# A change to a kernel

A Trainium2 kernel in Tile. Each change is traced through the code before it is run; then its result is given, and at the end why.

## The inputs

From the reference program:

~~~python
D_MODEL = 1024
BATCH = 1
SEQ = 256
DEPTH = 1
DA_HEAD_DIM = 128
DA_HEADS = D_MODEL // (2 * DA_HEAD_DIM)
SW_HEAD_DIM = 64
SW_HEADS = D_MODEL // SW_HEAD_DIM
SW_KV_HEADS = SW_HEADS // 8
WINDOW = 128
Q_BLOCK = 128
N_EXPERTS = 32
TOP_K = 4
D_FF = D_MODEL
SWIGLU_LIMIT = 7.0
SWIGLU_ALPHA = 1.702
MOE_BLOCK = 256
LN_EPS = 1e-5
DEEPNORM_ALPHA = (2.0 * DEPTH) ** 0.25
DEEPNORM_BETA = (8.0 * DEPTH) ** -0.25
NEG_INF = -1e30
DA_QK_COLS = DA_HEADS * 2 * DA_HEAD_DIM
DA_V_COLS = DA_HEADS * 2 * DA_HEAD_DIM
SW_Q_COLS = SW_HEADS * SW_HEAD_DIM
SW_KV_COLS = SW_KV_HEADS * SW_HEAD_DIM
D_IN = 2 * DA_QK_COLS + DA_V_COLS + SW_Q_COLS + 2 * SW_KV_COLS + 2 * D_MODEL
kernel_name = 'hybrid_diffattn_swa_moe_deepnorm'
_drawn_inputs = setup_inputs
def setup_inputs(seed: int = 0) -> dict:
    key = jax.random.key(seed)
    ks = jax.random.split(key, 14)
    f32 = jnp.float32
    x = jax.random.normal(ks[0], (BATCH, SEQ, D_MODEL), f32)
    col_scale = jnp.concatenate([
        jnp.ones((2 * DA_QK_COLS,), f32),
        jnp.full((DA_V_COLS,), DEEPNORM_BETA, f32),
        jnp.ones((SW_Q_COLS + SW_KV_COLS,), f32),
        jnp.full((SW_KV_COLS,), DEEPNORM_BETA, f32),
        jnp.ones((2 * D_MODEL,), f32)])
    w_in = jax.random.normal(ks[1], (DEPTH, D_MODEL, D_IN), f32) * (D_MODEL ** -0.5) * col_scale
    w_o = jax.random.normal(ks[2], (DEPTH, D_MODEL, D_MODEL), f32) * (D_MODEL ** -0.5) * DEEPNORM_BETA
    lambda_qk = jax.random.normal(ks[3], (DEPTH, 4, DA_HEAD_DIM), f32) * 0.1
    subln_g = 1.0 + 0.02 * jax.random.normal(ks[4], (DEPTH, 2 * DA_HEAD_DIM), f32)
    sinks = 0.5 * jax.random.normal(ks[5], (DEPTH, SW_HEADS), f32)
    ln_g = 1.0 + 0.02 * jax.random.normal(ks[6], (DEPTH, 2, D_MODEL), f32)
    ln_b = 0.02 * jax.random.normal(ks[7], (DEPTH, 2, D_MODEL), f32)
    w_router = jax.random.normal(ks[8], (DEPTH, D_MODEL, N_EXPERTS), f32) * (D_MODEL ** -0.5)
    b_router = 0.01 * jax.random.normal(ks[9], (DEPTH, N_EXPERTS), f32)
    w_up = jax.random.normal(ks[10], (DEPTH, N_EXPERTS, D_MODEL, 2 * D_FF), f32) * (D_MODEL ** -0.5) * DEEPNORM_BETA
    b_up = 0.01 * jax.random.normal(ks[11], (DEPTH, N_EXPERTS, 2 * D_FF), f32)
    w_down = jax.random.normal(ks[12], (DEPTH, N_EXPERTS, D_FF, D_MODEL), f32) * (D_FF ** -0.5) * DEEPNORM_BETA
    b_down = 0.01 * jax.random.normal(ks[13], (DEPTH, N_EXPERTS, D_MODEL), f32)
    return {'x': x, 'w_in': w_in, 'w_o': w_o, 'lambda_qk': lambda_qk, 'subln_g': subln_g,
            'sinks': sinks, 'ln_g': ln_g, 'ln_b': ln_b, 'w_router': w_router, 'b_router': b_router,
            'w_up': w_up, 'b_up': b_up, 'w_down': w_down, 'b_down': b_down}
def setup_inputs(seed=0):
    import zlib
    import numpy as np
    out = dict(_drawn_inputs(seed))
    spreads = {}
    factors = {'subln_g': 22.805, 'sinks': 37.13, 'b_router': 7.803, 'b_up': 26.671, 'b_down': 8.0}
    for name, (base, spread) in spreads.items():
        noise = np.random.default_rng([zlib.crc32(name.encode()), seed]).standard_normal(out[name].shape)
        drawn = base * np.exp(spread * noise) if base else spread * noise
        out[name] = jnp.asarray(drawn.astype(out[name].dtype))
    for name, factor in factors.items():
        out[name] = (out[name] * factor).astype(out[name].dtype)
    return out
~~~

## The kernel

This version passes the check below. Parts that the changes do not touch are left out, as marked.

~~~python
import math
from contextlib import ExitStack
import concourse.bass as bass
import concourse.tile as tile
from concourse import mybir
from concourse._compat import with_exitstack
from concourse.masks import make_identity
F32 = mybir.dt.float32
F32R = mybir.dt.float32r
BF = mybir.dt.bfloat16
I32 = mybir.dt.int32
U32 = mybir.dt.uint32
AF = mybir.ActivationFunctionType
OP = mybir.AluOpType
AX = mybir.AxisListType
PSUM = bass.MemoryType.PSUM
# ... lines 17 to 20 left out
NOT_HERE = 1000.0
def _rows(src, p, offset, row, n):
    return bass.AP(tensor=src.tensor, offset=src.offset + offset, ap=[[row, p], [1, n]])
@with_exitstack
def tile_hybrid(ctx, tc, x, w_in, w_o, lambda_qk, subln_g, sinks, ln_g, ln_b,
                w_router, b_router, w_up, b_up, w_down, b_down, out):
    nc = tc.nc
    D = 1024
    NE = 32
    S = 64
    Q = 32
    NX = (256 - S) // Q
    keep = ctx.enter_context(tc.tile_pool(name="keep", bufs=1, side="left"))
    slots_a = ctx.enter_context(tc.tile_pool(name="slots_a", bufs=1, side="left"))
    ctx.enter_context(tc.manual_schedule())
    def pool(stack, name, side="right", **kw):
        return stack.enter_context(tc.tile_pool(name=name, bufs=1, side=side, reuse_waits="tile", **kw))
    ident = keep.tile([128, 128], F32, name="ident")
    make_identity(nc, ident)
    iota_s = keep.tile([128, S], F32, name="iota_s")
    nc.gpsimd.iota(iota_s, pattern=[[1, S]], base=-int(NOT_HERE), channel_multiplier=0,
                   allow_small_or_imprecise_dtypes=True)
    iota_e = keep.tile([128, NE], F32, name="iota_e")
    nc.gpsimd.iota(iota_e, pattern=[[1, NE]], base=0, channel_multiplier=0, allow_small_or_imprecise_dtypes=True)
    mhalf = keep.tile([128, 8], F32, name="mhalf")
    nc.gpsimd.memset(mhalf, -0.5)
    ones = keep.tile([128, 128], BF, name="ones")
    nc.gpsimd.memset(ones, 1.0)
    bits = keep.tile([1, NE], F32, name="bits")
    tri = keep.tile([128, 128], BF, name="tri")
    hs = keep.tile([128, 2, 3, 8, 128], BF, name="hs")
    rankp = keep.tile([128, 2, NE], F32, name="rankp")
    gmat = keep.tile([128, 2, NE], F32, name="gmat")
    over = keep.tile([1, 5], I32, name="over")
    extra = keep.tile([1, NE], I32, name="extra")
    top = keep.tile([128, 2, 8], F32, name="top")
    idx = keep.tile([128, 2, 8], U32, name="idx")
# ... lines 58 to 63 stand in the diff
    first = [slots_a.tile([128, 8, D], F32, name=f"w{k}") for k in range(3)]
    ring = [first[1], None, first[2], first[0], None]
    def load(k, parts=None, n=None):
        e, i = divmod(k, 3)
        if e >= NE:
            return
        n = n or (4 if k > 3 * NE - 8 else 2)
        c = 8192 // n
        src = (w_up, e * D * 2048 + i * 8192, 16384) if i < 2 else (w_down, e * D * D, 8192)
        for part in parts or range(n):
            if k == 3 * NE - 1:
                ch, jh = divmod(part, 2)
                cs = slice(ch * 512, (ch + 1) * 512)
                nc.sync.dma_start(out=ring[k % 5][:, 4 * jh:4 * jh + 4, cs],
                                  in_=w_down[0, e].rearrange("(p j) c -> p j c", j=8)[:, 4 * jh:4 * jh + 4, cs])
            else:
                nc.sync.dma_start(out=ring[k % 5].rearrange("p j c -> p (j c)")[:, part * c:(part + 1) * c],
                                  in_=_rows(src[0], 128, src[1] + part * c, src[2], c))
    def weights(e):
        u = [ring[(3 * e + i) % 5].rearrange("p (j a) c -> p j (a c)", a=2) for i in range(2)]
        return u[0], u[1], ring[(3 * e + 2) % 5]
# ... lines 85 to 88 left out
    pp = hpsum.enter_context(tc.tile_pool(name="pp", bufs=2, side="left", space=PSUM, reuse_waits="tile"))
    ps = sc_x.enter_context(tc.tile_pool(name="ps", bufs=4, side="right", space=PSUM, reuse_waits="tile"))
    xn = wk.tile([128, 2, D], F32, name="xn", tag="bigK")
    for tt in range(2):
        for q in range(2):
            cs = slice(q * 512, (q + 1) * 512)
            nc.sync.dma_start(out=xn[:, tt, cs], in_=x[0, tt * 128:(tt + 1) * 128, cs])
# ... lines 96 to 107 left out
    nc.sync.dma_start(out=lq, in_=_rows(lambda_qk, 128, 0, 0, 512).rearrange("p (a b) -> p a b", a=4))
    sub = wk.tile([128, 256], F32, name="sub")
    nc.sync.dma_start(out=sub, in_=_rows(subln_g, 128, 0, 0, 256))
    sink = wk.tile([128, 16], F32, name="sink")
    nc.sync.dma_start(out=sink, in_=_rows(sinks, 128, 0, 0, 16))
# ... lines 113 to 119 left out
    nc.sync.dma_start(out=br, in_=_rows(b_router, 128, 0, 0, NE))
    fold = hp.tile([128, NE], F32, name="fold")
    dist = wk.tile([128, 256], F32, name="dist")
    nc.gpsimd.iota(dist, pattern=[[-1, 256]], base=128, channel_multiplier=1, allow_small_or_imprecise_dtypes=True)
    far = wa.tile([128, 256], F32, name="far", tag="a", bufs=2)
    distw = wk.tile([128, 256], F32, name="distw")
    nc.vector.tensor_scalar(far, dist, 0.0, BIG, op0=OP.is_lt, op1=OP.mult)
    nc.vector.tensor_scalar(distw, dist, 128.0, BIG, op0=OP.is_ge, op1=OP.mult)
# ... lines 128 to 130 left out
    def cut(src, shape, by):
        hi = hp.tile(shape, F32R, name="hi", bufs=2)
        lo = hp.tile(shape, F32R, name="lo", bufs=2)
        nc.scalar.copy(hi, src)
        by.tensor_sub(lo, src, hi)
        return hi, lo
    def src_of(w, kind, g, by):
        if kind == "t":
            return cut(w[:, :, g * 128:(g + 1) * 128], [128, 8, 128], by)
        ch, jq = g // 4, g % 4
        return cut(w[:, 2 * jq:2 * jq + 2, ch * 512:(ch + 1) * 512], [128, 2, 512], by)
# ... lines 142 to 146 left out
    def add(w, kind, groups, by):
# ... lines 148 to 158 left out
    def proj_n(i, jq, acc):
        hi, lo = made.pop(i)
        for tts in ((0,), (1,)) if jq in (0, 3) else ((0, 1),):
            for n, (a, b) in enumerate(((xh, hi), (xl, hi), (xh, lo))):
                for jj in range(2):
                    j = 2 * jq + jj
                    for tt in tts:
                        nc.tensor.matmul(acc[tt], a[:, j, tt * 128:(tt + 1) * 128], b[:, jj, :],
                                         start=(j == 0 and n == 0), stop=(j == 7 and n == 2))
    at, aT = {}, {}
    def scores_a(h):
        slope = 2.0 ** (-2.0 * (h + 1))
        for qi in (0, 1):
            K = (qi + 1) * 128
            p = ps.tile([128, 2, 256], F32, name="sc")
# ... lines 174 to 177 left out
            nc.vector.scalar_tensor_tensor(s[:, :, :K], dist[:, None, 256 - K:].to_broadcast([128, 2, K]),
                                           -slope, p[:, :, :K], op0=OP.mult, op1=OP.add)
            st = wa.tile([128, 6], F32, name="st", bufs=4)
            nc.vector.tensor_reduce(st[:, 0:2], s[:, :, :K], AX.X, OP.max, negate=True)
            at[h, qi] = (s, st, K)
    def exp_a(h):
        for qi in (0, 1):
            s, st, K = at[h, qi]
# ... lines 186 to 188 left out
    def mix_a(h):
        for qi in (0, 1):
            s, st, K = at[h, qi]
            nc.vector.reciprocal(st[:, 4:6], st[:, 2:4])
            nc.vector.tensor_scalar(s[:, 1, :K], s[:, 1, :K], st[:, 5:6], lam, op0=OP.mult, op1=OP.mult)
            a = wa.tile([128, 256], F32, name="a", bufs=2)
            nc.vector.scalar_tensor_tensor(a[:, :K], s[:, 0, :K], st[:, 4:5], s[:, 1, :K],
                                           op0=OP.mult, op1=OP.subtract)
            at[h, qi] = a
    def trans_a(h):
        p = pp.tile([128, 4, 128], F32, name="tr")
        nc.tensor.transpose(p[:, 0, :], at[h, 0][:, :128], ident)
        for k in range(2):
            nc.tensor.transpose(p[:, 1 + k, :], at[h, 1][:, k * 128:(k + 1) * 128], ident)
        aT[h] = wa.tile([128, 3, 128], F32, name="aT", bufs=2)
        nc.scalar.copy(aT[h], p[:, :3, :])
    def out_a(h):
        p = ps.tile([128, 2, 256], F32, name="sc")
        hc = slice(h * 256, (h + 1) * 256)
# ... lines 208 to 210 left out
        nc.scalar.copy(oa[:, :, hc], p)
        for qi in range(2):
            j = wa.tile([128, 256], F32, name="junk")
            nc.vector.scalar_tensor_tensor(j, p[:, qi, :], 1.0, oa[:, qi, hc], op0=OP.mult, op1=OP.mult,
                                           accum_out=ss[:, qi, h:h + 1])
    def norm_a():
        nc.vector.tensor_scalar(ss, ss, 1.0 / 256.0, EPS, op0=OP.mult, op1=OP.add)
        nc.gpsimd.tensor_tensor(ss.rearrange("p a b -> p (a b)"), ss.rearrange("p a b -> p (a b)"), mhalf, OP.pow)
    def norm_some(qi, h):
        hc = slice(h * 256, (h + 1) * 256)
        nc.vector.scalar_tensor_tensor(oa[:, qi, hc], oa[:, qi, hc], ss[:, qi, h:h + 1], sub, op0=OP.mult, op1=OP.mult)
# ... lines 222 to 224 left out
    def scores_b(b):
        qi, pr0, npr = batches[b]
        K = (qi + 1) * 128
        sb[b] = wb.tile([128, 2, npr, K], F32, name="sb", bufs=2)
        dd = distw if qi else dist[:, 128:]
        p = [ps.tile([128, npr, K], F32, name="sc") for o in range(2)]
        for i in range(npr):
            pr = pr0 + i
            for o in range(2):
                half = slice(o * 64, (o + 1) * 64)
                nc.tensor.matmul(p[o][:, i, :], qbT[half, pr, qi * 128:(qi + 1) * 128],
                                 kbT[half, pr // 4, :K], start=True, stop=True)
        for i in range(npr):
            for o in range(2):
                nc.vector.scalar_tensor_tensor(sb[b][:, o, i, :], dd, -slope_b[2 * (pr0 + i) + o],
                                               p[o][:, i, :], op0=OP.mult, op1=OP.add)
        sk = sink.rearrange("p (h o) -> p o h", o=2)[:, :, pr0:pr0 + npr]
        st = wb.tile([128, 3, 2, npr], F32, name="stb", bufs=2)
        stb[b] = st
        m, sm, es = st[:, 0], st[:, 1], st[:, 2]
        nc.vector.tensor_reduce(m, sb[b], AX.X, OP.max)
        nc.vector.tensor_max(m, m, sk)
        nc.vector.tensor_sub(es, sk, m)
        nc.vector.tensor_scalar(m, m, -1.0, None, op0=OP.mult)
# ... lines 249 to 256 left out
    def mix_b(b):
# ... lines 258 to 260 left out
        nc.vector.tensor_mul(sb[b], sb[b], sm[:, :, :, None].to_broadcast(list(sb[b].shape)))
    def trans_b(b):
        qi, pr0, npr = batches[b]
        nk = qi + 1
        sbT[b] = wb.tile([128, 2, nk, npr, 128], F32, name="sbT", bufs=2)
        for o in range(2):
            p = pp.tile([128, nk, npr, 128], F32, name="tr")
            for kt in range(nk):
                for i in range(npr):
                    nc.tensor.transpose(p[:, kt, i, :], sb[b][:, o, i, kt * 128:(kt + 1) * 128], ident)
            if o == 0:
                nc.scalar.copy(sbT[b][:, o], p)
            else:
                nc.vector.tensor_copy(sbT[b][:, o], p)
    def out_b(b):
        qi, pr0, npr = batches[b]
        g = pr0 // 4
        p = ps.tile([128, npr, 128], F32, name="sc")
# ... lines 279 to 282 left out
        nc.scalar.copy(mT[:, pr0:pr0 + npr, qi * 128:(qi + 1) * 128], p)
# ... lines 284 to 298 left out
    i_qa = add(w_qa, "t", range(8), nc.vector)
    i_ka = add(w_ka, "t", range(8), nc.vector)
    i_kv = add(w_kv, "t", range(2), nc.vector)
    i_va = add(w_va, "n", range(1), nc.vector)
    add(w_va, "n", range(1, 8), nc.gpsimd)
    cut_bu = []
    for cs in (slice(0, 1024), slice(1024, 2048)):
        cut_bu += [
            lambda cs=cs: nc.scalar.copy(bups[:, cs], bu[:, cs]),
            lambda cs=cs: nc.vector.tensor_sub(bu[:, cs], bu[:, cs], bups[:, cs]),
            lambda cs=cs: [nc.scalar.copy(bups[32 * k:32 * k + 32, cs], bu[32 * k:32 * k + 32, cs]) for k in (1, 2)],
            lambda cs=cs: nc.vector.tensor_sub(bu[64:96, cs], bu[64:96, cs], bups[64:96, cs]),
            lambda cs=cs: nc.scalar.copy(bups[64:96, cs], bu[64:96, cs])]
    ls = wk.tile([128, 2], F32, name="ls")
    lam = wk.tile([128, 1], F32, name="lam")
    more_prep = [
        lambda: nc.vector.tensor_mul(lq[:, 0, :], lq[:, 0, :], lq[:, 1, :]),
        lambda: nc.vector.tensor_mul(lq[:, 1, :], lq[:, 2, :], lq[:, 3, :]),
        lambda: nc.vector.tensor_reduce(ls, lq[:, 0:2, :], AX.X, OP.add),
        lambda: nc.scalar.activation(ls, ls, AF.Exp),
        lambda: nc.vector.scalar_tensor_tensor(lam, ls[:, 0:1], LAM_INIT, ls[:, 1:2], op0=OP.add, op1=OP.subtract),
        lambda: nc.vector.tensor_scalar(sub, sub, 1.0 - LAM_INIT, None, op0=OP.mult),
# ... lines 321 to 323 left out
    for tt in range(2):
        for q in range(2):
            p = pp.tile([128, 4, 128], F32, name="tr")
            for j in range(4):
                nc.tensor.transpose(p[:, j, :], xn[:, tt, (4 * q + j) * 128:(4 * q + j + 1) * 128], ident)
            if tt == q == 1:
                prefetch(0)
            a = (slice(None), slice(4 * q, 4 * q + 4), slice(tt * 128, (tt + 1) * 128))
            nc.scalar.copy(xh[a], p)
# ... lines 333 to 341 left out
    w_qb = first[0]
    load_cols(w_qb, 3072, 1024)
    i_qb = add(w_qb, "t", range(8), nc.gpsimd)
    kaT = wk.tile([128, 8, 256], F32, name="kaT", tag="bigK")
    for g in range(8):
        p = proj_t(i_ka + g)
        nc.scalar.copy(kaT[:, g, :], p)
        prefetch(i_ka + g + 2)
        cut_bu.pop(0)()
        if more_prep:
            more_prep.pop(0)()
    w_ga = first[1]
    load_cols(w_ga, 4352, 1024)
# ... lines 355 to 360 stand in the diff
        nc.gpsimd.memset(bits[:, i:i + 1], float(1 << (i % 16)))
    kbT = wk.tile([128, 2, 256], F32, name="kbT")
    vb = wk.tile([128, 2, 128], F32, name="vb")
    vbT = wa.tile([128, 256], F32, name="vbT", tag="junk")
    p = proj_t(i_kv)
    prefetch(i_va)
    for g in range(2):
        for o in range(2):
            nc.scalar.copy(kbT[o * 64:(o + 1) * 64, g, :], p[g * 64:(g + 1) * 64])
    p = proj_t(i_kv + 1)
    nc.scalar.copy(vbT, p)
    prefetch(i_va + 1)
    def vb_back():
        p = pp.tile([128, 4, 128], F32, name="tr")
        for tt in range(2):
            nc.tensor.transpose(p[:, tt, :], vbT[:, tt * 128:(tt + 1) * 128], ident)
        nc.scalar.copy(vb, p[:, 0:2, :])
        cut_bu.pop(0)()
    at_step(0, vb_back)
    oa = hp.tile([128, 2, D], F32, name="oa", tag="bigO")
    ss = hp.tile([128, 2, 4], F32, name="ss")
    va = wk.tile([128, 2, D], F32, name="va", tag="bigV")
    def natural(i0, step, evac):
        for ch in range(2):
            acc = [pp.tile([128, 512], F32, name="pj") for _ in range(2)]
            for jq in range(4):
                i = i0 + 4 * ch + jq
                proj_n(i, jq, acc)
                if jq == 3:
                    for tt in range(2):
                        evac(tt, slice(ch * 512, (ch + 1) * 512), acc[tt])
                prefetch(i + 2)
                run(step + 4 * ch + jq)
    natural(i_va, 0, lambda tt, cs, p: nc.scalar.copy(va[:, tt, cs], p))
    w_gb = first[2]
    load_cols(w_gb, 5376, 1024)
    i_gb = add(w_gb, "t", range(8), nc.gpsimd)
    qbT = wk.tile([128, 8, 256], F32, name="qbT", tag="bigK")
    mT = hp.tile([128, 8, 256], F32, name="mT", tag="bigM")
    for g in range(8):
# ... lines 401 to 403 left out
        if g == 4:
            wa_x.close()
            wb = pool(wb_x, "wb")
        run(8 + g)
    w_out = first[0].rearrange("p j c -> p (j c)").rearrange("p (a j c) -> p a j c", a=2, j=8)
    for ch in range(2):
        nc.sync.dma_start(out=w_out[:, ch], in_=w_o[0, :, ch * 512:(ch + 1) * 512].rearrange("(j p) c -> p j c", p=128))
    ga = wk.tile([128, 2, D], F32, name="ga", tag="bigV")
    natural(i_ga, 16, lambda tt, cs, p: nc.scalar.copy(ga[:, tt, cs], p))
    load(0)
    gb = {}
    def gate_a(ch):
        cs = slice(ch * 512, (ch + 1) * 512)
        nc.scalar.activation(ga[:, :, cs], ga[:, :, cs], AF.Sigmoid)
        nc.vector.tensor_mul(oa[:, :, cs], oa[:, :, cs], ga[:, :, cs])
    def join(pr):
        p = pp.tile([128, 2, 128], F32, name="tr")
        for tt in range(2):
            nc.tensor.transpose(p[:, tt, :], oa[:, tt, pr * 128:(pr + 1) * 128], ident)
        nc.vector.tensor_mul(mT[:, pr, :], mT[:, pr, :], gb[pr])
        nc.vector.tensor_add(mT[:, pr, :], mT[:, pr, :], p.rearrange("p a b -> p (a b)"))
# ... lines 425 to 440 left out
    ring[1] = pool(ctx, "slot_b1", side="left").tile([128, 8, D], F32, name="w3")
    load(1)
    y_pool = ctx.enter_context(tc.tile_pool(name="y_pool", bufs=1, side="right", space=PSUM, reuse_waits="tile"))
    y = [[y_pool.tile([128, 512], F32, name=f"y{tt}{ch}") for ch in range(2)] for tt in range(2)]
    h_t = hp.tile([128, 2, D], F32, name="h_t", tag="xh")
    for tt in range(2):
        nc.sync.dma_start(out=h_t[:, tt, :], in_=x[0, tt * 128:(tt + 1) * 128, :])
    lngb = hp.tile([128, 2, D], F32, name="lngb", tag="xl")
    nc.sync.dma_start(out=lngb[:, 0, :], in_=_rows(ln_g, 128, 0, 0, D))
    nc.sync.dma_start(out=lngb[:, 1, :], in_=_rows(ln_b, 128, 0, 0, D))
    load(2)
    ident_a = hp.tile([128, 128], F32, name="ident_a")
    nc.gpsimd.tensor_scalar(ident_a, ident, ALPHA, None, op0=OP.mult)
    lg = hp.tile([128, 2, NE], F32, name="lg")
    hereb = hp.tile([128, 2, NE], BF, name="hereb")
# ... lines 456 to 458 left out
    def project(tt, ch, between=None):
        p = pp.tile([128, 512], F32, name="pj")
        for pr in range(8):
            if between:
                between(pr)
            nc.tensor.matmul(p, mT[:, pr, tt * 128:(tt + 1) * 128], w_out[:, ch, pr, :],
                             start=(pr == 0), stop=(pr == 7))
        cs = slice(ch * 512, (ch + 1) * 512)
        nc.vector.scalar_tensor_tensor(h_t[:, tt, cs], h_t[:, tt, cs], ALPHA, p, op0=OP.mult, op1=OP.add)
        nc.vector.bn_stats(hst[:, tt, ch, :], h_t[:, tt, cs])
    def norm_h(tt):
# ... lines 470 to 472 left out
        for ch in range(2):
            cs = slice(ch * 512, (ch + 1) * 512)
            nc.vector.scalar_tensor_tensor(h_t[:, tt, cs], h_t[:, tt, cs], mv[:, 0:1], lngb[:, 0, cs],
                                           op0=OP.subtract, op1=OP.mult)
            nc.vector.scalar_tensor_tensor(h_t[:, tt, cs], h_t[:, tt, cs], mv[:, 2:3], lngb[:, 1, cs],
                                           op0=OP.mult, op1=OP.add)
    rests = {}
    def cut_h(tt, k):
        left = rests.get(tt, h_t[:, tt].rearrange("p (i j) -> p j i", j=8))
        if tt not in rests:
            rests[tt] = hp.tile([128, 8, 128], F32, name="res", tag="hi", bufs=2)
        for jh in range(2):
            js = slice(4 * jh, 4 * jh + 4)
            nc.scalar.copy(hs[:, tt, k, js], left[:, js])
        return left
    def left_h(tt, k, left, jh, by):
        js = slice(4 * jh, 4 * jh + 4)
        by.tensor_sub(rests[tt][:, js], left[:, js], hs[:, tt, k, js])
    def turn_h(tt, q):
        p = pp.tile([128, 4, 128], F32, name="tr")
        for j in range(4):
            nc.tensor.transpose(p[:, j, :], h_t[:, tt, (4 * q + j) * 128:(4 * q + j + 1) * 128], ident)
        (nc.vector.tensor_copy, nc.scalar.copy)[q](hT[:, 4 * q:4 * q + 4, :], p)
    def logits(tt):
        p = pp.tile([128, 512], F32, name="pj")
        for j in range(8):
            g = j % 4
            nc.tensor.matmul(p[g * NE:(g + 1) * NE, :128], wr[:, j, :], hT[:, j, :], start=(j < 4), stop=(j >= 4),
                             tile_position=(0, g * NE))
        nc.vector.tensor_copy(lT, p[:, :128])
    def choose(tt):
# ... lines 504 to 508 left out
        eq = hp.tile([128, 4, NE], F32, name="eq", tag="gbt", bufs=3)
        nc.vector.tensor_tensor(eq, iota_e[:, None, :].to_broadcast([128, 4, NE]),
                                idx[:, tt, 0:4, None].to_broadcast([128, 4, NE]), OP.is_equal)
        with nc.allow_low_precision("sums of four of 0 and 1, at most one of them 1"):
            nc.vector.tensor_reduce(hereb[:, tt], eq.rearrange("p k e -> p e k"), AX.X, OP.add)
    def start_y(tt, chs=(0, 1)):
        for ch in chs:
            nc.tensor.matmul(y[tt][ch], ident_a, h_t[:, tt, ch * 512:(ch + 1) * 512], start=True, stop=False,
                             skip_group_check=True)
    def join_some(pr):
        if 1 <= pr <= 3:
            join(4 + pr)
# ... lines 521 to 523 left out
    project(1, 0, lambda pr: turn_h(0, pr - 6) if pr > 5 else None)
    logits(0)
    load(3, (0,), 2)
    project(1, 1, lambda pr: choose(0) if pr == 2 else None)
    for k in range(2):
        left = cut_h(0, k)
        for jh in range(2):
            left_h(0, k, left, jh, nc.gpsimd)
# ... lines 532 to 538 left out
    left = cut_h(1, 0)
    left_h(1, 0, left, 0, nc.gpsimd)
    logits(1)
    left_h(1, 0, left, 1, nc.vector)
    start_y(1, (1,))
    choose(1)
    left = cut_h(1, 1)
    left_h(1, 1, left, 0, nc.gpsimd)
    left_h(1, 1, left, 1, nc.vector)
    cut_h(1, 2)
    prk = pp.tile([128, 2, NE], F32, name="tr")
    nc.tensor.matmul(prk[:, 0, :], tri, hereb[:, 0, :], start=True, stop=True)
    nc.tensor.matmul(prk[:, 1, :], ones, hereb[:, 0, :], start=True, stop=False)
    nc.tensor.matmul(prk[:, 1, :], tri, hereb[:, 1, :], start=False, stop=True)
    nc.vector.scalar_tensor_tensor(rankp, hereb, -NOT_HERE, prk, op0=OP.mult, op1=OP.add)
    pc = pp.tile([128, 512], F32, name="pj")
    for tt in range(2):
        nc.tensor.matmul(pc[0:1, :NE], ones[:, 0:1], hereb[:, tt, :], start=(tt == 0), stop=(tt == 1))
    nc.vector.tensor_copy(count, pc[0:1, :NE])
    hpsum.close()
    hx.close()
# ... lines 560 to 566 stand in the diff
            nc.vector.tensor_tensor(eq[:, tt], iota_e[:, None, :].to_broadcast([128, 4, NE]),
                                    idx[:, tt, 0:4, None].to_broadcast([128, 4, NE]), OP.is_equal)
        nc.vector.tensor_reduce(gs, gate, AX.X, OP.add)
        nc.vector.reciprocal(gs, gs)
# ... lines 571 to 578 stand in the diff
            nc.vector.tensor_scalar(f if k else c, count, float(S + Q * k), None, op0=OP.is_gt)
            if k < 2:
                nc.vector.tensor_mul(w, f if k else c, bits)
                nc.vector.tensor_reduce(word[:, 2 * k:2 * k + 2], w.rearrange("p (a b) -> p a b", a=2), AX.X, OP.add)
            if k == 0:
                nc.vector.tensor_copy(word[:, 4:5], c[:, 0:1])
            if k == 1:
                nc.vector.tensor_add(word[:, 4:5], word[:, 4:5], word[:, 2:3])
                nc.vector.tensor_add(word[:, 4:5], word[:, 4:5], word[:, 3:4])
                nc.vector.tensor_copy(over, word)
            if k:
                nc.vector.tensor_add(c, c, f)
        nc.vector.tensor_copy(extra, c)
    def add_b_down(bd):
# ... lines 593 to 599 stand in the diff
                nc.tensor.matmul(y[tt][ch], gT[:, tt, :], bd[:NE, ch * 512:(ch + 1) * 512], start=False,
                                 stop=False, skip_group_check=True)
    def place(rk, n, ph=None):
        ph = mp.tile([128, 2, n], BF, name=f"ph{n}") if ph is None else ph
# ... lines 604 to 613 stand in the diff
            for tt in range(2):
                for k in range(3):
                    nc.tensor.matmul(p[:, j, :], hs[:, tt, k, j, :], ph[:, tt, :],
                                     start=(tt == 0 and k == 0), stop=(tt == 1 and k == 2))
# ... lines 618 to 628 stand in the diff
        return pm.tile([128, 128, 2, 2], F32, name=f"h{b}", bufs=1)
    def up(e, n, b, h, xg, u, js):
        G = 128 // n
        def cols16(t, q):
            o = 16 // G * q + 4 * b
            return t.rearrange("p (i r) -> p i r", r=16)[:, :, o:o + 4]
        if js[0] == 0:
            for q in range(G):
                nc.tensor.matmul(h[q * n:(q + 1) * n], sel[:, e:e + 1].to_broadcast([96, n]), cols16(bups, q),
                                 start=True, stop=False, tile_position=(0, q * n))
        for j in js:
# ... lines 640 to 689 stand in the diff
        p = down(d, Q, [actT], p and p[2])
        for o in range(4):
            (nc.vector.tensor_copy, nc.scalar.copy)[o % 2](
                yb[o // 2 * S:o // 2 * S + Q, o % 2 * 256:(o % 2 + 1) * 256], p[o * Q:(o + 1) * Q, :256])
    def more_back(pgt, yb):
        for tt in range(2):
            for o in range(2):
                part = slice(o * S, o * S + Q)
                nc.tensor.matmul(y[tt][o], pgt[part, tt, :], yb[part], start=False, stop=False,
                                 skip_group_check=True, tile_position=(o * S, 0))
    def is_over(e, k=0):
        return tc.If(((words[2 * k + e // 16] >> (e % 16)) & 1) == 1, preferred_fallthrough_block=False)
    ring[4] = pool(ctx, "slot_b2", side="left").tile([128, 8, D], F32, name="w4")
# ... lines 703 to 731 stand in the diff
                n = nc.values_load(extra[:, e:e + 1], min_val=1, max_val=NX,
# ... lines 733 to 754 stand in the diff
        h = [h_tile(0), h_tile(1)]
        for j in range(4):
            for b in range(2):
                up(e, S, b, h[b], xg_of[e], u0, (j,))
            if e == 0 and j % 2:
                load(5, (j // 2,), 2)
        if e == 0:
# ... lines 762 to 790 stand in the diff
            if e == NE - 2:
# ... lines 792 to 823 stand in the diff
    def second_norm():
        for tt in range(2):
            nc.vector.bn_stats(st[:, tt, 0, :], y[tt][0])
        for tt in range(2):
            nc.vector.bn_stats(st[:, tt, 1, :], y[tt][1])
            nc.vector.bn_aggr(mv[:, tt, 0:2], st[:, tt])
            rstd_of(mv[:, tt, 2:3], mv[:, tt, 1:2])
        nc.vector.scalar_tensor_tensor(mv[:, 0, 3:4], mv[:, 0, 0:1], -1.0, mv[:, 0, 2:3], op0=OP.mult, op1=OP.mult)
        nc.scalar.activation(ot[:, 0, 512:], y[0][1], AF.Identity, bias=mv[:, 0, 3:4], scale=mv[:, 0, 2:3])
        nc.gpsimd.tensor_mul(ot[:, 0, 512:], ot[:, 0, 512:], tail[:, 0, 512:])
        nc.gpsimd.tensor_add(ot[:, 0, 512:], ot[:, 0, 512:], tail[:, 1, 512:])
        for tt, ch in ((0, 0), (1, 0), (1, 1)):
            cs = slice(ch * 512, (ch + 1) * 512)
            nc.vector.scalar_tensor_tensor(ot[:, tt, cs], y[tt][ch], mv[:, tt, 0:1], tail[:, 0, cs],
                                           op0=OP.subtract, op1=OP.mult)
            nc.vector.scalar_tensor_tensor(ot[:, tt, cs], ot[:, tt, cs], mv[:, tt, 2:3], tail[:, 1, cs],
                                           op0=OP.mult, op1=OP.add)
        for tt, ch, by in ((0, 0, nc.sync), (1, 0, nc.sync), (0, 1, nc.scalar), (1, 1, nc.sync)):
# ... lines 842 to 850 stand in the diff
def kernel(**inputs):
    import numpy as _np
    import concourse.bacc as _bacc
    import concourse.tile as _tile
    from concourse import mybir as _mybir
    from concourse.bass_utils import run_bass_kernel_spmd as _run
    nc = _bacc.Bacc("TRN2", target_bir_lowering=False, num_devices=1)
    arrays, args = {}, []
    for name in _INS:
        a = _np.ascontiguousarray(inputs[name])
        arrays[f"in_{name}_dram"] = a
        args.append(nc.dram_tensor(f"in_{name}_dram", a.shape, _mybir.dt.from_np(a.dtype), kind="ExternalInput").ap())
    args.append(nc.dram_tensor("out_0_dram", _OUT, F32, kind="ExternalOutput").ap())
    with _tile.TileContext(nc) as tc:
# ... lines 865 to 867 left out
~~~

## The check

Each version is built for the chip and then run in the instruction-level simulator with its race detector on. The run must end, and the outputs must be finite and agree with the reference within bounds. A version can fail by a data race, a semaphore race, a deadlock, NaN or inf, wrong values, a read of memory that it has not written, or a refusal by the build. The simulator fills memory that was never written with NaN and refuses most reads of bytes that still belong to an earlier tile. Tile gives a tile its slot at its first write; tiles of one tag take their slots in the order in which the code first writes them, while other ready work may be reordered; a deadlock over slots is found when the kernel is built.

## Change 1, to the kernel above

~~~diff
--- before.py
+++ after.py
@@ -58,6 +58,8 @@
     count = keep.tile([1, NE], F32, name="count")
     bups = keep.tile([96, 2048], BF, name="bups")
     sel = keep.tile([96, NE], BF, name="sel")
+    slot = keep.tile([128, 2], F32, name="slot")
+    nc.gpsimd.iota(slot, pattern=[[0, 2]], base=0, channel_multiplier=1, allow_small_or_imprecise_dtypes=True)
     def rstd_of(dst, var):
         nc.vector.tensor_scalar(dst, var, EPS, None, op0=OP.add)
         nc.gpsimd.tensor_tensor(dst, dst, mhalf[:, :1], OP.pow)
@@ -355,6 +357,8 @@
     i_ga = add(w_ga, "n", range(8), nc.gpsimd)
     for k in range(3):
         nc.gpsimd.tensor_copy(sel[32 * k:32 * k + 32, :], ident[32 * k:32 * k + 32, 32 * k:32 * k + 32])
+    nc.vector.tensor_scalar(slot[:, 1:2], slot[:, 1:2], float(S), -float(S), op0=OP.is_ge, op1=OP.mult)
+    nc.vector.tensor_add(slot[:, 0:1], slot[:, 0:1], slot[:, 1:2])
     for k in range(4):
         nc.gpsimd.tensor_copy(fold[32 * k:32 * k + 32, :], ident[32 * k:32 * k + 32, 32 * k:32 * k + 32])
     for i in range(NE):
@@ -560,7 +564,7 @@
     def gates():
         gate = mp.tile([128, 2, 4], F32, name="gate")
         gs = mp.tile([128, 2], F32, name="gs")
-        eq = mp.tile([128, 2, 4, NE], F32, name="eq", tag="sg")
+        eq = mp.tile([128, 2, 4, NE], F32, name="eq", tag="sg", bufs=1)
         nc.vector.tensor_sub(gate, top[:, :, 0:4], top[:, :, 0:1].to_broadcast([128, 2, 4]))
         nc.scalar.activation(gate, gate, AF.Exp)
         for tt in range(2):
@@ -571,8 +575,18 @@
         nc.vector.tensor_mul(gate, gate, gs[:, :, None].to_broadcast([128, 2, 4]))
         nc.vector.tensor_mul(eq, eq, gate[:, :, :, None].to_broadcast([128, 2, 4, NE]))
         nc.vector.tensor_reduce(gmat, eq.rearrange("p t k e -> p t e k"), AX.X, OP.add)
+        left = eq[:, :, 0]
+        for k in range(3):
+            nc.vector.tensor_copy(gm3[:, :, :, k], left if k else gmat)
+            if k < 2:
+                nc.vector.tensor_sub(left, left if k else gmat, gm3[:, :, :, k])
+    def turn_ranks():
+        p = pm.tile([128, 2, 128], F32, name="pr", tag="m")
+        for tt in range(2):
+            nc.tensor.transpose(p[:NE, tt, :], rankp[:, tt, :], ident)
+        nc.vector.tensor_scalar(rankT, p[:NE], NOT_HERE, None, op0=OP.add)
     def counts():
-        cnt = mp.tile([1, 3, NE], F32, name="cnt", tag="sg")
+        cnt = mp.tile([1, 3, NE], F32, name="cnt", tag="sg", bufs=1)
         word = mp.tile([1, 5], F32, name="word")
         c, f, w = (cnt[:, k, :] for k in range(3))
         for k in range(NX):
@@ -593,7 +607,7 @@
         p = pm.tile([128, 2, 128], F32, name="pb", tag="m")
         for tt in range(2):
             nc.tensor.transpose(p[:NE, tt, :], gmat[:, tt, :], ident)
-        gT = mp.tile([NE, 2, 128], F32, name="gT", tag="sg")
+        gT = mp.tile([NE, 2, 128], F32, name="gT", tag="sg", bufs=1)
         nc.vector.tensor_copy(gT, p[:NE])
         for tt in range(2):
             for ch in range(2):
@@ -604,10 +618,18 @@
         for tt in range(2):
             nc.vector.tensor_scalar(ph[:, tt, :], iota_s[:, :n], rk[:, tt:tt + 1], None, op0=OP.is_equal)
         return ph
-    def place_back(pg, e, rk, r, n):
+    def place_back(pg, rk, r, n):
         for tt in range(2):
             nc.gpsimd.tensor_scalar(pg[:, tt], iota_s[:, None, :n].to_broadcast([128, r, n]), rk[:, tt:tt + 1],
-                                    gmat[:, tt, e:e + 1], op0=OP.is_equal, op1=OP.mult)
+                                    None, op0=OP.is_equal)
+    def slot_gates(ph, e, n, p, gs=None):
+        for tt in range(2):
+            for o in range(128 // n):
+                nc.tensor.matmul(p[o * n:(o + 1) * n], ph[:, tt, :], gm3[:, tt, e, :],
+                                 start=(tt == 0), stop=(tt == 1), tile_position=(0, o * n))
+        gs = mp.tile([128, 1], F32, name="gs") if gs is None else gs
+        nc.vector.tensor_reduce(gs, p, AX.X, OP.add)
+        return gs
     def gather(ph, n, p=None, xg=None, copy=nc.scalar.copy):
         p = pm.tile([128, 8, n], F32, name="p", tag="m") if p is None else p
         for j in range(8):
@@ -618,11 +640,22 @@
         xg = mp.tile([128, 8, n], F32, name="xg", tag="xg") if xg is None else xg
         copy(xg, p)
         return xg
+    halves = [slice(r * S, (r + 1) * S) for r in range(2)]
+    def ways_back(e):
+        p = pm.tile([128, 2, 256], F32, name="p2", tag="m")
+        for k in range(2):
+            for r in range(2):
+                one = e - 1 + (k if e == NE - 1 else r ^ k)
+                nc.tensor.matmul(p[halves[r], k, :], sel[:NE, one:one + 1].to_broadcast([NE, S]),
+                                 rankT.rearrange("p a b -> p (a b)"), start=True, stop=True, tile_position=(0, r * S))
+        wb = mp.tile([128, 2, 2, 128], F32R, name="wb", bufs=1)
+        nc.vector.tensor_scalar(wb.rearrange("p k a b -> p k (a b)"), p, slot[:, 0:1], None, op0=OP.is_equal)
+        return wb
     def way_back(pg, pgt=None, p=None):
         p = pm.tile([128, 2, 128], F32, name="p2", tag="m") if p is None else p
         for tt in range(2):
             nc.tensor.transpose(p[:, tt, :], pg[:, tt].rearrange("p o s -> p (o s)"), ident)
-        pgt = mp.tile([128, 2, 128], F32, name="pgt", tag="pgt") if pgt is None else pgt
+        pgt = mp.tile([128, 2, 128], F32, name="pgt", tag="pgt", bufs=1) if pgt is None else pgt
         nc.vector.tensor_copy(pgt, p)
         return pgt
     def h_tile(b):
@@ -640,50 +673,60 @@
             for q in range(G):
                 nc.tensor.matmul(h[q * n:(q + 1) * n], xg[:, j, :], cols16(u[:, j % 4, :], q),
                                  start=False, stop=(j == 7), tile_position=(0, q * n))
-    def swiglu(h, act, tmp=None):
+    def swiglu(h, act, gs, tmp=None):
         gt = h[:, :, :, 0].rearrange("p i c -> p c i")
         ut = h[:, :, :, 1].rearrange("p i c -> p c i")
-        g, sg, u = tmp or (mp.tile([128, 2, 128], F32, name="g", bufs=1), mp.tile([128, 2, 128], F32, name="sg"),
+        g, sg, u = tmp or (mp.tile([128, 2, 128], F32, name="g", bufs=1), mp.tile([128, 2, 128], F32, name="sg", bufs=1),
                            mp.tile([128, 2, 128], F32, name="u", bufs=1))
         nc.vector.tensor_scalar(g, gt, 7.0, None, op0=OP.min)
         nc.scalar.activation(sg, g, AF.Sigmoid, scale=1.702)
         nc.vector.tensor_scalar(u, ut, 7.0, -7.0, op0=OP.min, op1=OP.max)
         nc.vector.scalar_tensor_tensor(u, u, 1.0, g, op0=OP.add, op1=OP.mult)
-        nc.vector.tensor_mul(act, u, sg)
+        nc.vector.scalar_tensor_tensor(act, u, gs, sg, op0=OP.mult, op1=OP.mult)
     def trans(act, actT, p=None):
         p = pm.tile([128, 2, 128], F32, name="pt", tag="m") if p is None else p
         for c in range(2):
             nc.tensor.transpose(p[:, c, :], act[:, c, :], ident)
         nc.scalar.copy(actT, p)
-    def down(d, n, actT, p=None):
+    def down(d, n, actT, p=None, swap=0):
         G = 128 // n
         w = D // G
         p = pm.tile([128, 512], F32, name="pd", tag="m") if p is None else p
         for k in range(8):
             q, c = divmod(k, 8 // G)
-            for o in range(G):
-                nc.tensor.matmul(p[o * n:(o + 1) * n, :w], actT[c // 2][:, c % 2, q * n:(q + 1) * n], d[:, k, o * w:(o + 1) * w],
-                                 start=(k == 0), stop=(k == 7), tile_position=(0, o * n))
+            for r in range(G):
+                o = r ^ swap
+                nc.tensor.matmul(p[r * n:(r + 1) * n, :w], actT[c // 2][:, c % 2, q * n:(q + 1) * n], d[:, k, o * w:(o + 1) * w],
+                                 start=(k == 0), stop=(k == 7), tile_position=(0, r * n))
         return p
-    def last_down(d, actT, yb):
+    def keep_two(r, o, cs, p):
+        at = (halves[r], o, cs)
+        nc.scalar.copy(yh[at], p)
+        nc.vector.tensor_sub(yl[at], p, yh[at])
+    def last_down(d, actT):
         for ch in range(2):
             p = [pm.tile([128, 512], F32, name="pd", tag="m"), pm.tile([128, 512], F32, name="pd", tag=f"h{ch}", bufs=1)]
             for k in range(8):
                 q, c = divmod(k, 4)
                 for o in range(2):
                     cs = slice(ch * 512 + o * 256, ch * 512 + (o + 1) * 256)
-                    nc.tensor.matmul(p[o][o * S:(o + 1) * S, :256], actT[c // 2][:, c % 2, q * S:(q + 1) * S], d[:, k, cs],
+                    nc.tensor.matmul(p[o][halves[o], :256], actT[c // 2][:, c % 2, q * S:(q + 1) * S], d[:, k, cs],
                                      start=(k == 0), stop=(k == 7), tile_position=(0, o * S))
                 if ch == 1 and k == 3:
-                    combine(pgt, yb, (0,))
+                    last_back(0)
             for o in range(2):
-                (nc.vector.tensor_copy, nc.scalar.copy)[o](yb[S:, ch, o * 256:(o + 1) * 256],
-                                                           p[o][o * S:(o + 1) * S, :256])
-    def combine(pgt, yb, chs=(0, 1), last=False):
-        for tt in range(2):
-            for o in chs:
-                nc.tensor.matmul(y[tt][o], pgt[:, tt, :], yb[:, o, :], start=False, stop=last,
-                                 skip_group_check=True)
+                keep_two(o, ch, slice(o * 256, (o + 1) * 256), p[o][halves[o], :256])
+        last_back(1)
+    def back(at, o, rows, k, **kw):
+        for part in (yh, yl):
+            for tt in range(2):
+                nc.tensor.matmul(y[tt][o], at[rows, k, tt, :], part[rows, o, :], start=False,
+                                 stop=False, skip_group_check=True, **kw)
+    def last_back(ch):
+        back(wb, ch, slice(0, 128), 1)
+    def combine(at):
+        for o in range(2):
+            back(at, o, slice(0, 128), o)
     def more_down(d, act, actT, pg, pgt, yb, p=None):
         trans(act, actT, p and p[0])
         way_back(pg, pgt, p and p[1])
@@ -703,29 +746,34 @@
     load(4)
     mp = ctx.enter_context(tc.tile_pool(name="moe", bufs=2, side="left", reuse_waits="tile"))
     pm = ctx.enter_context(tc.tile_pool(name="pm", bufs=2, side="left", space=PSUM, reuse_waits="tile"))
-    bd = mp.tile([NE, D], F32, name="bd", bufs=1)
-    nc.sync.dma_start(out=bd, in_=b_down[0])
-    xg_of, pgt, yb, pg = {}, None, None, None
-    xg_of[0] = gather(place(rankp[:, :, 0], S), S)
+    yh, yl = (mp.tile([128, 2, 512], F32R, name=k, bufs=1) for k in ("yh", "yl"))
+    gm3 = mp.tile([128, 2, NE, 3], BF, name="gm3", bufs=1)
+    rankT = mp.tile([NE, 2, 128], BF, name="rankT", bufs=1)
+    xg_of, gs_of = {}, {}
+    ph = place(rankp[:, :, 0], S)
+    xg_of[0] = gather(ph, S)
     counts()
     gates()
+    turn_ranks()
+    gs_of[0] = slot_gates(ph, 0, S, pm.tile([128, 3], F32, name="ps", tag="m"))
     def general():
-        d = ring[2]
+        d = ring[SLOT]
         df = d.rearrange("p j c -> p (j c)")
         act2 = mp.tile([128, 2, 128], F32, name="more", bufs=1)
         actT2 = mp.tile([128, 2, 128], F32, name="moreT", bufs=1)
         yb2 = mp.tile([128, 512], F32, name="yb2", bufs=1)
-        pgt2 = mp.tile([128, 2, 128], F32, name="pgt2", tag="pgt")
-        pg2 = mp.tile([128, 2, 4, Q], F32, name="pg2", tag="pg")
+        pgt2 = mp.tile([128, 2, 128], F32, name="pgt2", tag="pgt", bufs=1)
+        pg2 = mp.tile([128, 2, 4, Q], F32, name="pg2", tag="pg", bufs=1)
         rk = mp.tile([128, 2], F32, name="rk")
         ph2 = mp.tile([128, 2, Q], BF, name=f"ph{Q}")
         xg2 = mp.tile([128, 8, Q], F32, name="xg", tag="xg")
-        tmp = [mp.tile([128, 2, 128], F32, name=k, **kw) for k, kw in (("g", {"bufs": 1}), ("sg", {}), ("u", {"bufs": 1}))]
+        gs2 = mp.tile([128, 1], F32, name="gs")
+        tmp = [mp.tile([128, 2, 128], F32, name=k, **kw) for k, kw in (("g", {"bufs": 1}), ("sg", {"bufs": 1}), ("u", {"bufs": 1}))]
         m = [pm.tile([128, 512], F32, name=f"m{k}", tag="m") for k in range(2)]
         three = [m[k].rearrange("p (a b) -> p a b", b=128)[:, 0:2] for k in range(2)]
         for e in range(NE):
             def again(i):
-                nc.sync.dma_start(out=df, in_=_rows(w_up, 128, e * D * 2048 + i * 8192, 16384, 8192))
+                nc.scalar.dma_start(out=df, in_=_rows(w_up, 128, e * D * 2048 + i * 8192, 16384, 8192))
                 return d.rearrange("p (j a) c -> p j (a c)", a=2)
             with is_over(e, 1 if e else 0):
                 nc.vector.tensor_scalar(rk, rankp[:, :, e], float(S if e else S - Q), None, op0=OP.subtract)
@@ -733,22 +781,22 @@
                                    skip_runtime_bounds_check_because="a count of at most 256 tokens")
                 with tc.For_i(1 if e else 0, n, 1):
                     nc.vector.tensor_scalar(rk, rk, float(Q), None, op0=OP.subtract)
-                    place_back(pg2, e, rk, 4, Q)
+                    place_back(pg2, rk, 4, Q)
                     place(rk, Q, ph2)
                     gather(ph2, Q, m[0].rearrange("p (a b) -> p a b", b=Q)[:, 0:8], xg2)
+                    slot_gates(ph2, e, Q, m[0][:, 256:259], gs2)
                     h2 = m[1].rearrange("p (i a b) -> p i a b", a=2, b=2)
                     for i in range(2):
                         up(e, Q, 0, h2, xg2, again(i), range(4 * i, 4 * i + 4))
-                    swiglu(h2, act2, tmp)
-                    nc.sync.dma_start(out=df, in_=_rows(w_down, 128, e * D * D, 8192, 8192))
+                    swiglu(h2, act2, gs2, tmp)
+                    nc.scalar.dma_start(out=df, in_=_rows(w_down, 128, e * D * D, 8192, 8192))
                     more_down(d, act2, actT2, pg2, pgt2, yb2, three + [m[0]])
                     more_back(pgt2, yb2)
+    LATE = 25
+    SLOT = (3 * LATE + 2) % 5
     for e in range(NE):
         par = e % 2
         u0, u1, d = weights(e)
-        if par == 0:
-            pg = mp.tile([128, 2, 2, S], F32, name="pg", tag="pg")
-        place_back(pg[:, :, par:par + 1], e, rankp[:, :, e], 1, S)
         ph = place(rankp[:, :, e + 1], S) if e + 1 < NE else None
         act = [mp.tile([128, 2, 128], F32, name=f"act{b}", bufs=1) for b in range(2)]
         actT = [mp.tile([128, 2, 128], F32, name=f"actT{b}", bufs=1) for b in range(2)]
@@ -762,29 +810,32 @@
             words = [nc.values_load(over[:, k:k + 1], skip_runtime_bounds_check_because="a word of 16 flags")
                      for k in range(5)]
         if par == 1:
-            pgt = way_back(pg)
+            wb = ways_back(e)
         if e < NE - 2:
             for b in range(2):
                 up(e, S, b, h[b], xg_of[e], u1, range(4, 8))
-                swiglu(h[b], act[b])
+                swiglu(h[b], act[b], gs_of[e])
         else:
             for j in range(4, 8):
                 for b in range(2):
                     up(e, S, b, h[b], xg_of[e], u1, (j,))
             for b in range(2):
-                swiglu(h[b], act[b])
+                swiglu(h[b], act[b], gs_of[e])
         if e > 0:
             with is_over(e):
                 act2 = mp.tile([128, 2, 128], F32, name="more", bufs=1)
-                pg2 = mp.tile([128, 2, 4, Q], F32, name="pg2", tag="pg")
+                pg2 = mp.tile([128, 2, 4, Q], F32, name="pg2", tag="pg", bufs=1)
                 rk = mp.tile([128, 2], F32, name="rk")
                 nc.vector.tensor_scalar(rk, rankp[:, :, e], float(S), None, op0=OP.subtract)
-                xg2 = gather(place(rk, Q), Q, pm.tile([128, 8, Q], F32, name="p", tag="h0", bufs=1))
-                place_back(pg2, e, rk, 4, Q)
-                h2 = h_tile(1)
+                ph2 = place(rk, Q)
+                p = pm.tile([128, 512], F32, name="p", tag="h0", bufs=1)
+                xg2 = gather(ph2, Q, p[:, :256].rearrange("p (a b) -> p a b", b=Q))
+                gs2 = slot_gates(ph2, e, Q, p[:, 256:259])
+                place_back(pg2, rk, 4, Q)
+                h2 = h_tile(0)
                 for i, u in enumerate((u0, u1)):
                     up(e, Q, 0, h2, xg2, u, range(4 * i, 4 * i + 4))
-                swiglu(h2, act2)
+                swiglu(h2, act2, gs2)
             load(3 * e + 5)
         if e < NE - 1:
             load(3 * e + 6)
@@ -792,32 +843,40 @@
                 tail = ring[3 * NE % 5]
                 for k in range(2):
                     nc.sync.dma_start(out=tail[:, k, :], in_=_rows((ln_g, ln_b)[k], 128, D, 0, D))
-        if e == 22:
+                bd = tail[:NE, 2, :]
+                nc.sync.dma_start(out=bd, in_=b_down[0])
+        if par == 0 and e > 0:
+            combine(wb)
+        if e == NE - 1:
+            for r in range(2):
+                back(wb, r, halves[r], 0, tile_position=(r * S, 0))
+            for part in (yh, yl):
+                for r in range(2):
+                    nc.gpsimd.memset(part[halves[r], :, (1 - r) * 256:(2 - r) * 256].bitcast(F32), 0.0)
             add_b_down(bd)
-        if par == 0 and e > 0:
-            combine(pgt, yb)
+        ptg = pm.tile([128, 512], F32, name="ptg", tag="h0", bufs=1)
         if e + 1 < NE:
             xg_of[e + 1] = gather(ph, S, copy=nc.vector.tensor_copy)
-        for b in range(2):
-            trans(act[b], actT[b])
-        if par == 0:
-            yb = mp.tile([128, 2, 512], F32, name="yb", bufs=1)
-        mine = slice(par * S, (par + 1) * S)
+            gs_of[e + 1] = slot_gates(ph, e + 1, S, ptg[:, 256:259])
+        trans(act[0], actT[0], ptg[:, :256].rearrange("p (a b) -> p a b", b=128))
+        trans(act[1], actT[1])
         if e < NE - 1:
-            p = down(d, S, actT)
-            for o in range(2):
-                (nc.vector.tensor_copy, nc.scalar.copy)[o](yb[mine, o, :], p[o * S:(o + 1) * S, :])
+            p = down(d, S, actT, swap=par)
+            for r in range(2):
+                keep_two(r, r ^ par, slice(0, 512), p[halves[r]])
         else:
-            last_down(d, actT, yb)
+            last_down(d, actT)
         if e > 0:
             with is_over(e):
                 actT2 = mp.tile([128, 2, 128], F32, name="moreT", bufs=1)
                 yb2 = mp.tile([128, 512], F32, name="yb2", bufs=1)
-                pgt2 = mp.tile([128, 2, 128], F32, name="pgt2", tag="pgt")
+                pgt2 = mp.tile([128, 2, 128], F32, name="pgt2", tag="pgt", bufs=1)
                 more_down(d, act2, actT2, pg2, pgt2, yb2)
                 more_back(pgt2, yb2)
         load(3 * e + 7)
-    combine(pgt, yb, (1,), last=True)
+        if e == LATE:
+            with tc.If(words[4] > 0, preferred_fallthrough_block=False):
+                general()
     ot = tail[:, 4:6, :]
     mv = mp.tile([128, 2, 4], F32, name="mv", bufs=1)
     st = mp.tile([128, 2, 2, 6], F32, name="st", bufs=1)
@@ -842,9 +901,6 @@
             cs = slice(ch * 512, (ch + 1) * 512)
             by.dma_start(out=out[0, tt * 128:(tt + 1) * 128, cs], in_=ot[:, tt, cs])
     second_norm()
-    with tc.If(words[4] > 0, preferred_fallthrough_block=False):
-        general()
-        second_norm()
 _INS = ['x', 'w_in', 'w_o', 'lambda_qk', 'subln_g', 'sinks', 'ln_g', 'ln_b', 'w_router', 'b_router',
         'w_up', 'b_up', 'w_down', 'b_down']
 _OUT = (1, 256, 1024)
~~~

### Trace

1. Hunks, in order.
- Adds `slot` [128,2] F32 in `keep`, iota of the partition number, then folded modulo S.
- Tag `sg` (`eq`, `cnt`, `gT`, `sg`) goes to `bufs=1`. `gates` cuts `gmat` into three BF parts, `gm3`. `turn_ranks` fills `rankT` (PSUM tag `m`).
- `place_back` loses the gate. New `slot_gates` (matmul into 3 PSUM columns, reduce into `gs`). New `ways_back` fills `wb` F32R. `pgt` gets `bufs=1`.
- `swiglu` multiplies by `gs`. `down` gains `swap`. `keep_two` splits results into `yh`, `yl`. `back`, `last_back` and `combine` are rewritten.
- `bd` moves into `tail[:NE, 2, :]`. `general` uses `ring[SLOT]` and the scalar queue.
- Overflow block: `p` and `h2` both on tag `h0`. New `ptg` on `h0`. Extra work at e=31. `general` runs at e=25. The second `second_norm` is removed.

2. Is `slot` right? Both columns hold p; column 1 becomes -64 for p≥64, so column 0 is p mod 64. In `ways_back`, `sel[:NE, one]` broadcast picks row `one` of `rankT`, so `wb[r*64+s, k, token]` is 1 where the rank equals s. `rankp` is rank-1000 for chosen tokens, so `rankT` holds rank (0..255, exact in BF) or about 1000 and above, which never equals 0..63. `p` is 2×256 F32, 2 KiB, one bank. k=1's `start=True` clears bits only, and k=0's data stays for the compare.

3. Do `gm3` and `gs` give the gate? k=0 copies `gmat`, `left = gmat - gm3[0]`; k=1 and k=2 take the remainders. `left` lies in `eq`, dead after the `gmat` reduce. `slot_gates` writes groups on partitions 0-63 and 64-127 (or four quadrants for Q), each with `start=(tt == 0)`. The Trainium skill, PSUM — Partial Sum Buffer, states that groups in different quadrants of a bank are independent. `gs[o*n+s]` is the gate of slot s, matching h rows `q*n+s`; empty slots give 0.

4. Pairing, e=4 and e=5. e=4, swap 0: `yh[half r, o=r]` holds expert 4, column half r. e=5, swap 1: `yh[half r, r^1]` holds expert 5, column half r^1. So o=0 has experts (4,5) on halves (0,1), and o=1 has (5,4). `ways_back(5)` uses `one = 4 + (r ^ k)`: k=0 gives (4,5), k=1 gives (5,4). `combine(wb)` at e=6 uses k=o and stands before `keep_two` of e=6 overwrites. All four quarters of `yh` and `yl` are written before the first read at e=2.

5. e=31. `one = 30 + k`. `back(wb, r, halves[r], 0, ...)` adds expert 30 from `yh[half r, r]` into `y[tt][r]`. The two row tiles target `y[tt][0]` and `y[tt][1]`, separate PSUM tiles, so no bank is shared. The memsets zero columns 256:512 on half 0 and 0:256 on half 1. `keep_two(o, ch, o*256..)` fills exactly the complement. `last_back(ch)` with k=1 sums both halves, each column getting one non-zero term. `last_back(0)` is issued at ch=1, k=3, after ch=0's `keep_two`.

6. Operand legality. In `keep_two`, `yl[at]`, `yh[at]` and `p` start on the same partition, with one PSUM input. For even e, half r comes from `p[halves[r]]`, so no partition shift occurs. F32R written by `scalar.copy` and `tensor_sub` is the form of `cut`; `wb` holds 0/1. The memset writes through `.bitcast(F32)`; whether the builder accepts that for a later F32R read, the Trainium skill does not say. No matmul into `y` now has `stop=True`; all carry `skip_group_check=True`, and the PSUM page states that the last flag has no effect on hardware.

7. Tag `h0`, one slot. Per expert: `h[0]`, read by `swiglu`; in the If `p`, then `h2`; then `ptg`. In the If, `p` is read by the gather copy and the `gs2` reduce, neither needing `h2`. `ptg` is first written by `slot_gates`, whose `start=True` clears the bank's bits, then by transposes into columns 0:256, which overwrite. `h_tile(0)` of e+1 waits for the `actT[0]` copy and the `gs` reduce, both satisfiable. At e=31 `ptg` is read before `last_down` takes `h0`. In `general`, `m[0][:, 256:259]` is disjoint from the gather columns and reduced before `trans` reuses `m[0]`.

8. Tag `gs`, two slots. Order: `gates`' gs, `gs_of[0]`, `gs_of[1]`, then per e an optional `gs2` and `gs_of[e+1]`. `gs2` is written after `swiglu` has read `gs_of[e]` and dies inside the If. In `general` at e=25, `gs_of[26]` holds one slot and `gs2` takes the other, free since e=25's use. Tag `xg` likewise: `xg_of[26]` live, `xg2` takes the other slot.

9. Single-slot tags. `sg`: `cnt`, `eq`, then `sg` tiles, each dead before the next. `gT` at e=31 follows that expert's `swiglu`. `wb` of e=25 stays live to `combine` at e=26; `general` does not touch its tag. `ways_back(27)` follows that `combine`. `pg2` is written in the first If and read in the second, and `general` takes `pg` and `pgt` after both. `act2`, `actT2`, `yb2` are dead by then.

10. Does `general` clobber live weights? SLOT = 77 mod 5 = 2, the `w_down` of e=25, last read by `down` and `more_down` above. Loads at e=25: k=80 to slot 0, 81 to slot 1, `load(82)` to slot 2, issued just before `general`. So `general`, if entered, overwrites `ring[2]` after load 82. k=82 is 3·27+1, the second `w_up` half of expert 27, read at e=27 as `u1 = ring[82 % 5]`. No later load refills it: e=26 loads 83, 84, 85 into slots 3, 4, 0. Had `general` stood before `load(3 * e + 7)`, the slot was free; as printed, expert 27 would use the last `w_down` left in `df`.

11. Is `general` entered? `word[4]` is `c[0]` (count of expert 0 above 64) plus the words for counts above 96. The mean count is 256·4/32 = 32. Logits have spread about 1 over tokens; `b_router` has spread 0.078, and the mean of `h` per feature is small (`ln_b` 0.02, `ln_g` near 1). The pick chance 0.125 moves by about 0.2 per unit of bias, so a 2.5-sigma expert reaches about 0.17, some 44 tokens with spread 6. The large `subln_g` makes attention output dominate `h`: scale about 22.8·0.8·0.5·0.6 ≈ 5 against 1.19·x. That output is normalised value mixes; the ALiBi slopes 1/4 to 1/256 make nearby tokens share context, so tokens are correlated and counts are more uneven. `a` is a difference of two softmaxes with `lam` near 0.2, and flat heads average many values, giving a direction shared across tokens. The per-token sigmoid gate averages 0.5 and keeps part of it. A shared component of 0.5 to 0.7 of the logit spread lifts the top expert by over 1, to a pick chance near 0.4, about 100 tokens. A count above 96 is therefore plausible to likely.

12. `bd` in `tail[:NE, 2, :]`: `tail` is `ring[1]`, loaded at e=30 after k=91 was read; rows 0, 1, 2 and 4:6 are disjoint, and `add_b_down` reads it at e=31.

13. Weighing. No certain race, slot cycle or unwritten read shows. The one fault is step 10: finite wrong weights for half of expert 27's up projection, conditional on `words[4] > 0`. Tile orders the writes on the same tile, so it would appear as wrong values. Step 11 makes entry more likely than not. A build refusal over space or the bitcast memset is a lesser possibility. Forecast: wrong values.

Verdict before the run: it gives wrong values (chance of passing: 40 in 100).

### Result

The version passed the check.

## Why change 1 passed

A near version failed with a data race:

~~~text
PsumBankConflict: PSUM bank conflict (core 0): PE WRITE(y00_2058) and the earlier PE WRITE(y00_2058) both use PSUM bank 4, partitions 0-31, and nothing orders them: the earlier instruction is PE instruction #7169 and engine PE is only synchronized with PE instructions through #7158. PSUM collision: two Tensor Engine matmuls from different row tiles (stationary operands at SBUF partitions 0 and 64, tiling mode 64x128) write the same PSUM bank quadrant (partitions 0-127 and 0-127) without ordering. The PE array runs different row tiles of one tiling mode concurrently; on trn2 this is NRT error 1004 (PSUM_COLLISION) at 4 or more fp32 columns per matmul and silently wrong sums at 1-2 columns.
[cut]
~~~

From that version to this one:

~~~diff
--- before.py
+++ after.py
@@ -646,5 +646,5 @@
         for k in range(2):
             for r in range(2):
-                one = e - 1 + (r ^ k)
+                one = e - 1 + (k if e == NE - 1 else r ^ k)
                 nc.tensor.matmul(p[halves[r], k, :], sel[:NE, one:one + 1].to_broadcast([NE, S]),
                                  rankT.rearrange("p a b -> p (a b)"), start=True, stop=True, tile_position=(0, r * S))
@@ -718,12 +718,11 @@
                 keep_two(o, ch, slice(o * 256, (o + 1) * 256), p[o][halves[o], :256])
         last_back(1)
-    def back(at, o, rows, k, cs=slice(0, 512), tts=(0, 1), **kw):
+    def back(at, o, rows, k, **kw):
         for part in (yh, yl):
-            for tt in tts:
-                nc.tensor.matmul(y[tt][o][:, cs], at[rows, k, tt, :], part[rows, o, cs], start=False,
+            for tt in range(2):
+                nc.tensor.matmul(y[tt][o], at[rows, k, tt, :], part[rows, o, :], start=False,
                                  stop=False, skip_group_check=True, **kw)
     def last_back(ch):
-        for o in range(2):
-            back(wb, ch, halves[o], 1 - o, slice(o * 256, (o + 1) * 256), tile_position=(o * S, 0))
+        back(wb, ch, slice(0, 128), 1)
     def combine(at):
         for o in range(2):
@@ -851,5 +850,8 @@
         if e == NE - 1:
             for r in range(2):
-                back(wb, r, halves[r], r, tile_position=(r * S, 0))
+                back(wb, r, halves[r], 0, tile_position=(r * S, 0))
+            for part in (yh, yl):
+                for r in range(2):
+                    nc.gpsimd.memset(part[halves[r], :, (1 - r) * 256:(2 - r) * 256].bitcast(F32), 0.0)
             add_b_down(bd)
         ptg = pm.tile([128, 512], F32, name="ptg", tag="h0", bufs=1)
~~~

The most delicate place is the write-back of experts 30 and 31 into `y`. In the near version `last_back` looped `for o in range(2)` with `tile_position=(o * S, 0)`, so stationary rows at partitions 0 and 64 both wrote the same tile `y[tt][ch]`. That matches the message: both writes on `y00_2058`, bank 4, "stationary operands at SBUF partitions 0 and 64". The message and the Trainium skill, PSUM — Partial Sum Buffer, agree: different row tiles of one tiling mode may not write one bank and quadrant unsynchronised.

The passing version uses `back(wb, ch, slice(0, 128), 1)`, one full-height matmul per tile and part. It is correct because the memsets zero the columns of `yh` and `yl` that `keep_two` leaves unwritten, and `one` gives expert 31 on both halves at k=1. The remaining row-tiled call, `back(wb, r, halves[r], 0, ...)`, and `more_back` send each row tile to a different tile, `y[tt][0]` or `y[tt][1]`.

Separately, `load(3 * e + 7)` fills slot 82 mod 5 = 2 just before `general`, which overwrites `ring[2]`. `words[4]` is not printed, but a pass points to `tc.If(words[4] > 0, ...)` not being taken for these inputs; the taken path is likely not run and reads as a latent fault. The simulator pass settles nothing about the chip.

The trace in hindsight. Step 11 went wrong: "A count above 96 is therefore plausible to likely." It rested on an assumed "shared component of 0.5 to 0.7 of the logit spread" that no printed line supports. The same step computed a mean of 32 tokens and about 44 for a favoured expert. `word[:, 4:5]` is non-zero only if expert 0 exceeds 64 tokens or some expert exceeds 96, two to three times the mean. `x` and `w_router` are independent draws, and `norm_some` rescales per token. Step 13 then promoted this guess to "more likely than not" and ranked a conditional fault above a pass.

Step 10's arithmetic holds: SLOT = 77 mod 5 = 2, load 82 lands in slot 2, and e=26 loads slots 3, 4, 0. The passing version still has this hazard, likely unexercised. Step 5 correctly closed the row-tile bank risk that the near version hit.

To carry over. When a fault sits only inside a data-dependent `tc.If`, compare the branch threshold with the counts that the input distribution supports before ranking it above a pass. When matmuls of one tiling mode with different row `tile_position` accumulate into PSUM and nothing orders them, check that each row tile writes a different PSUM tile.
